# Transformer block with local attention, gated convolution and squared-ReLU MLP

A Trainium2 kernel in Tile, and a series of changes to it. Each change is traced through the code, then its result is given.

The kernel splits each fp32 operand of its large projections and attention products into a high and a low part, and sums partial products in PSUM. Attention runs pair by pair: `weave` interleaves score, transpose and value steps with the next pair's QKV matmuls, or with gate tiles for the last pair. Gate tiles 8 to 15 and the `wcnv` and up projections use a seven-product Strassen-Winograd scheme in `product`; gate tiles 0 to 7 and QKV have stages of their own, and the remaining projections use `plain`. `pin` chains every matmul in program order, while scalar, vector and DMA work follows tracked data dependences, and `gate` also ties some of it to the latest matmul. Tiles share a fixed number of slots per tag, so when all are taken a new tile waits until an earlier tile of its tag has had its last access.

## The inputs

The reference program's inputs, by name, type and shape:

~~~text
x: float32 [1, 1024, 1024]
norm1_g: float32 [1024]
w_in: float32 [1024, 6144]
q_norm_g: float32 [64]
k_norm_g: float32 [64]
rel_bias: float32 [16, 513]
conv_w: float32 [3, 1024]
conv_b: float32 [1024]
w_attn_proj: float32 [1024, 1024]
w_conv_proj: float32 [1024, 1024]
w_gate: float32 [1024, 2048]
b_gate: float32 [2048]
w_out: float32 [1024, 1024]
norm2_g: float32 [1024]
w_up: float32 [1024, 4096]
w_down: float32 [4096, 1024]
~~~

## The kernel

This version passes the check below.

~~~python
from contextlib import ExitStack
import concourse.bass as bass
import concourse.tile as tile
from concourse import mybir
from concourse._compat import with_exitstack
from concourse.masks import make_identity
F32 = mybir.dt.float32
F32R = mybir.dt.float32r
AF = mybir.ActivationFunctionType
ALU = mybir.AluOpType
AX = mybir.AxisListType
PSUM = bass.MemoryType.PSUM
DRAM = bass.MemoryType.DRAM
P = 128
S = 1024
D = 1024
NH = 16
DH = 64
FF = 4096
NT = S // P
ND = D // P
HC = 512
EPS = 1e-6
NEG = -1e30
C_BG = 0
C_CW = 16
C_CB = 40
C_GQ = 48
C_GK = 49
C_G1 = 50
C_G2 = 58
NSV = 66
@with_exitstack
def block_kernel(ctx, tc, x, xt, wqkv, wcnv, wgate, wcp, wap, wout, wup, wdown,
                 biasw, svec, out):
    nc = tc.nc
    const = ctx.enter_context(tc.tile_pool(name="const", bufs=1))
    dram = ctx.enter_context(tc.tile_pool(name="dram", bufs=1, space=DRAM))
    sv = const.tile([P, NSV], F32, name="sv")
    nc.scalar.dma_start(sv[:], svec)
    ident = const.tile([P, P], F32, name="ident")
    make_identity(nc, ident)
    ones = const.tile([P, P], F32, name="ones")
    nc.gpsimd.memset(ones[:], 1.0)
    nhalf = const.tile([P, 8], F32, name="nhalf")
    nc.gpsimd.memset(nhalf[:], -0.5)
    gq8 = const.tile([P, 1], F32, name="gq8")
    nc.vector.tensor_scalar(gq8[:], sv[:, C_GQ:C_GQ + 1], DH ** -0.5, None, op0=ALU.mult)
    last = [None]
    def pin(ins):
        if last[0] is not None:
            tc.add_manual_dep(ins.ins, last[0].ins.name, mybir.DependencyInfo(
                mybir.DependencyClass.NoSync, mybir.DependencyReason.DATA), reason="order")
        last[0] = ins
    def matmul(ps, lhsT, rhs, start, stop, chain=False):
        pin(nc.tensor.matmul(ps, lhsT, rhs, start=start, stop=stop, skip_group_check=chain))
    def transpose(o, i):
        pin(nc.tensor.transpose(o, i, ident[:]))
    def split(hi, lo, src):
        return (nc.scalar.copy(hi, src),
                nc.vector.tensor_tensor(lo, src, hi.bitcast(F32), op=ALU.subtract))
    def gate(ins):
        tc.add_manual_dep(ins.ins, last[0].ins.name, mybir.DependencyInfo(
            mybir.DependencyClass.NoSync, mybir.DependencyReason.DATA), reason="order")
        return ins
    def fetch_w(src, shape, name, pool=None):
        raw = (pool or wp[0]).tile([P] + shape, F32, name=f"r_{name}",
                                   tag="xn" if pool else "raw", bufs=2 if pool else wp[2])
        nc.sync.dma_start(raw[:], src)
        return raw
    def split_w(raw, name, gated=False):
        w = wp[0].tile([P, 2] + list(raw.shape[1:]), F32R, name=f"w_{name}", tag="w", bufs=wp[1])
        ins = split(w[:, 0], w[:, 1], raw[:])
        if gated:
            for i in ins:
                gate(i)
        return w
    def load_w(src, shape, name):
        return split_w(fetch_w(src, shape, name), name)
    def load_t(src, name):
        return [load_w(src[u], [4, P], f"{name}_{u}") for u in range(2)]
    def rstd(y, t, v):
        nc.gpsimd.tensor_tensor(y, v, nhalf[:, :v.shape[1]], op=ALU.pow)
        nc.gpsimd.tensor_tensor(t, y, y, op=ALU.mult)
        nc.gpsimd.tensor_tensor(t, t, v, op=ALU.mult)
    turn = [0]
    def bank(name):
        pool, tag = banks[turn[0] % len(banks)]
        turn[0] += 1
        return pool.tile([P, HC], F32, name=name, tag=tag)
    def t_stages(src, mov, evac, name, order=None):
        st = {}
        def load():
            st["w"] = load_t(src, name)
        def mm(c, kt):
            def go():
                if kt == 0:
                    st[c] = bank(f"ps_{name}_{c}")
                w = st["w"][kt % 2]
                for n, (i, j) in enumerate(((0, 0), (1, 0), (0, 1))):
                    matmul(st[c][:], w[:, i, kt // 2, :], mov[c][:, j, kt, :],
                           kt == 0 and n == 0, kt == ND - 1 and n == 2)
                if kt == ND - 1:
                    evac(c, st[c])
            return go
        return load, [[mm(c, kt) for kt in range(ND)] for c in range(2)]
    hpool = ExitStack()
    apool = hpool.enter_context(tc.tile_pool(name="apool", bufs=2))
    hT = [apool.tile([P, 2, ND, HC], F32R, name=f"hT{c}", tag="act") for c in range(2)]
    rr = const.tile([P, 2, NT], F32, name="rr")
    rb = const.tile([P, S], F32, name="rb")
    const.tile([P, 368], F32, name="pad")
    psm = ExitStack()
    psmm = psm.enter_context(tc.tile_pool(name="psmm", bufs=2, space=PSUM))
    banks = [(psmm, "mm")] * 2
    att = ExitStack()
    aws = ExitStack()
    aw = aws.enter_context(tc.tile_pool(name="aw", bufs=2))
    a1 = att.enter_context(tc.tile_pool(name="a1", bufs=2))
    wp = (aw, 6, 2)
    attp = ExitStack()
    pst = attp.enter_context(tc.tile_pool(name="pst", bufs=3, space=PSUM))
    pss = attp.enter_context(tc.tile_pool(name="pss", bufs=1, space=PSUM))
    psv = attp.enter_context(tc.tile_pool(name="psv", bufs=1, space=PSUM))
    aoD = [dram.tile([P, S], F32, name=f"aoD{p}") for p in range(NH // 2)]
    gD = [dram.tile([P, S], F32, name=f"gD{t}") for t in range(16)]
    mcD = [dram.tile([P, S], F32, name=f"mcD{t}") for t in range(ND)]
    yD = [dram.tile([P, S], F32, name=f"yD{t}") for t in range(ND)]
    mD = [dram.tile([P, S], F32, name=f"mD{t}") for t in range(ND)]
    x2D = [dram.tile([P, S], F32, name=f"x2D{t}") for t in range(ND)]
    h2D = [dram.tile([P, S], F32, name=f"h2D{t}") for t in range(ND)]
    uD = [dram.tile([P, S], F32, name=f"uD{t}") for t in range(FF // P)]
    def row_load(pool, st, parts=1, then=None):
        xg = pool.tile([P, ND, P], F32, name=f"xt{st}", tag="xt", bufs=4)
        n = ND // parts
        for i in range(parts):
            nc.sync.dma_start(xg[:, i * n:(i + 1) * n], xt[st, :, i * n:(i + 1) * n])
            if then:
                then(i)
        return xg
    def row_cut(xg, st, parts=1, gated=False, then=None):
        so = (st % 4) * P
        h = hT[st // 4]
        n = ND // parts
        for i in range(parts):
            k = slice(i * n, (i + 1) * n)
            g = sv[:, C_G1 + i * n:C_G1 + (i + 1) * n].unsqueeze(2).to_broadcast([P, n, P])
            ins = (nc.vector.tensor_tensor(xg[:, k], xg[:, k], g, op=ALU.mult),)
            ins += split(h[:, 0, k, so:so + P], h[:, 1, k, so:so + P], xg[:, k])
            if gated:
                for j in ins:
                    gate(j)
            if then:
                then(i)
    def row_scale(pool, sts):
        n, a = len(sts), sts[0]
        w = pool.tile([P, 4, 4], F32, name=f"rw{a}", tag="rw")
        ss, v, y, t = (w[:, i, :n] for i in range(4))
        for st in sts:
            xn = pool.tile([P, D], F32, name=f"xn{st}", tag="xn")
            nc.sync.dma_start(xn[:], x[st * P:(st + 1) * P, :])
            nc.scalar.activation(xn[:], xn[:], AF.Square, accum_out=w[:, 0, st - a:st - a + 1])
        nc.gpsimd.tensor_scalar(v, ss, 1.0 / D, EPS, op0=ALU.mult, op1=ALU.add)
        nc.gpsimd.tensor_scalar(rr[:, 1, a:a + n], v, EPS, None, op0=ALU.mult)
        rstd(y, t, v)
        nc.gpsimd.tensor_scalar(t, t, -0.5, 1.5, op0=ALU.mult, op1=ALU.add)
        nc.gpsimd.tensor_tensor(rr[:, 0, a:a + n], y, t, op=ALU.mult)
    biast = {}
    def load_bias(p, h):
        if p >= NH // 2:
            return
        bt = biast[p, h] = a1.tile([P, 5 * P], F32, name=f"b{p}_{h}", tag="bias")
        nc.sync.dma_start(bt[:], biasw[2 * p + h])
        nc.gpsimd.memset(bt[0:64, 576:640], NEG)
        nc.gpsimd.memset(bt[64:128, 0:64], NEG)
    PA = [slice(0, DH), slice(DH, P)]
    class Pair:
        pass
    def qkv_stages(p):
        c = Pair()
        c.qq, c.k2, c.qn = [None] * 2, [None] * 2, [None] * 2
        c.raw, c.ws = [None] * 4, [None] * 4
        def fetch(u, pool=None):
            c.raw[u] = fetch_w(wqkv[p, u], [2, 384], f"q{p}_{u}", pool)
        def cut(u, gated=True):
            c.ws[u] = split_w(c.raw[u], f"q{p}_{u}", gated)
        def mm(st, dt):
            hf, s4 = st // 4, st % 4
            def go():
                if st == 0 and dt == 0:
                    c.vt = a1.tile([P, NT, 2, 2, DH], F32R, name=f"vt{p}", tag="vt")
                if s4 == 0 and dt == 0:
                    c.qn[hf] = a1.tile([P, 4, 2, P], F32, name=f"qn{p}_{hf}", tag="qn")
                if dt == 0:
                    c.ps = bank(f"psq{p}_{st}")
                def mms(kt, ps, first, end):
                    for i, j in ps:
                        matmul(c.ps[:, :384], hT[hf][:, i, kt, s4 * P:(s4 + 1) * P],
                               c.ws[kt // 2][:, j, kt % 2, :], first and (i, j) == (0, 0),
                               end and (i, j) == (1, 0))
                if p == 0 and st == 0:
                    mms(dt, ((0, 0), (0, 1)), dt == 0, False)
                    if dt == ND - 1:
                        for kt in range(ND):
                            mms(kt, ((1, 0),), False, kt == ND - 1)
                else:
                    mms(dt, ((0, 0), (0, 1), (1, 0)), dt == 0, dt == ND - 1)
                if dt == ND - 1:
                    evac(st, c.ps)
            return go
        def evac(st, ps):
            hf, s4 = st // 4, st % 4
            qk = ps[:, 0:256].rearrange("p (a b) -> p a b", a=4)
            sq = aw.tile([P, 4, DH], F32, name=f"sq{p}_{st}", tag="sq")
            n = 2 if p == 0 else 1
            b, m = st % n, st - st % n
            if b == 0:
                c.qw = a1.tile([P, 3, 4 * n], F32, name=f"qw{p}_{st}", tag=f"qw{n}")
            w = c.qw
            ss, v, y = (w[:, i, 4 * b:4 * b + 4] for i in range(3))
            nc.scalar.square(sq[:], qk)
            nc.vector.tensor_reduce(ss, sq[:], axis=AX.X, op=ALU.add)
            nc.gpsimd.tensor_scalar(v, ss, 1.0 / DH, rr[:, 1, st:st + 1], op0=ALU.mult, op1=ALU.add)
            if b == n - 1:
                va, ya, ta = (w[:, i, :] for i in (1, 2, 0))
                rstd(ya, ta, va)
                nc.gpsimd.tensor_scalar(ta, ta, -0.5, 1.5, op0=ALU.mult, op1=ALU.add)
                nc.gpsimd.tensor_tensor(ya, ya, ta, op=ALU.mult)
            pv = ps[:, 256:384].rearrange("p (h d) -> p h d", h=2)
            vh, vl = c.vt[:, st, :, 0, :], c.vt[:, st, :, 1, :]
            r = rr[:, 0, st:st + 1]
            def values():
                gate(nc.scalar.activation(vh, pv, AF.Copy, scale=r))
                gate(nc.vector.scalar_tensor_tensor(vl, pv, r, vh.bitcast(F32),
                                                    op0=ALU.mult, op1=ALU.subtract))
            def normed():
                gate(nc.vector.tensor_tensor(
                    c.qn[hf][:, s4].rearrange("p a (h d) -> p (a h) d", h=2),
                    qk, y.unsqueeze(2).to_broadcast([P, 4, DH]), op=ALU.mult))
            later(VN[0], values)
            later(QN[0] + 8 * (n - 1 - b), normed)
        def tr_q(hf):
            def go():
                tq = pst.tile([P, HC], F32, name=f"tq{p}_{hf}", tag="tp")
                for s4 in range(4):
                    transpose(tq[:, s4 * P:(s4 + 1) * P], c.qn[hf][:, s4, 0, :])
                hl = a1.tile([P, 2, HC], F32R, name=f"qh{p}_{hf}", tag="qh", bufs=1)
                nc.scalar.activation(hl[:, 0], tq[:], AF.Copy, scale=gq8[:])
                nc.vector.scalar_tensor_tensor(hl[:, 1], tq[:], gq8[:], hl[:, 0].bitcast(F32),
                                               op0=ALU.mult, op1=ALU.subtract)
                c.qq[hf] = [a1.tile([P, 2, HC], F32R, name=f"q{t}{p}_{hf}", tag=f"q{t}")
                            for t in range(2)]
                for t in range(2):
                    for h in range(2):
                        for o in range(2):
                            nc.sync.dma_start(c.qq[hf][t][PA[o], h, :].bitcast(F32),
                                              hl[PA[h], t].bitcast(F32))
            return go
        def tr_k(hf):
            def go():
                tk = pst.tile([P, HC], F32, name=f"tk{p}_{hf}", tag="tp")
                for s4 in range(4):
                    transpose(tk[:, s4 * P:(s4 + 1) * P], c.qn[hf][:, s4, 1, :])
                kh = a1.tile([P, 2, HC], F32R, name=f"kh{p}_{hf}", tag="kh", bufs=1)
                gk = sv[:, C_GK:C_GK + 1]
                nc.scalar.activation(kh[:, 0], tk[:], AF.Copy, scale=gk)
                nc.vector.scalar_tensor_tensor(kh[:, 1], tk[:], gk, kh[:, 0].bitcast(F32),
                                               op0=ALU.mult, op1=ALU.subtract)
                k2 = c.k2[hf] = a1.tile([P, 2, HC], F32R, name=f"k2{p}_{hf}", tag="k2", bufs=3)
                for h in range(2):
                    for t in range(2):
                        nc.sync.dma_start(k2[PA[t], h, :].bitcast(F32), kh[PA[h], t].bitcast(F32))
            return go
        tiles = [[mm(st, dt) for dt in range(ND)] for st in range(NT)]
        return c, fetch, cut, tiles, [[tr_q(hf), tr_k(hf)] for hf in range(2)]
    def skip():
        pass
    def unit_stages(p, c, m, h):
        lo = slice(h * DH, h * DH + DH)
        pr = {}
        def scores(b):
            i = 2 * m + b
            k0, k1 = P * max(0, i - 4), P * (i + 1)
            w = k1 - k0
            qo = (i % 4) * P
            def go():
                sc = pss.tile([P, 2 * HC], F32, name=f"s{p}_{h}_{i}", tag="s")
                for f in range(2):
                    a, e = max(k0, f * HC), min(k1, (f + 1) * HC)
                    if a < e:
                        o = f * HC
                        for t in range(2):
                            matmul(sc[:, a:e], c.qq[i // 4][t][:, h, qo:qo + P],
                                   c.k2[f][:, h, a - o:e - o], t == 0, t == 1)
                pt = a2.tile([P, 5 * P], F32, name=f"p{p}_{h}_{i}", tag="pr", bufs=4)
                sm = a2.tile([P, 3], F32, name=f"sm{p}_{h}_{i}", tag="sm", bufs=4)
                pw = pt[:, :w]
                nc.vector.tensor_tensor_reduce(pw, sc[:, k0:k1], biast[p, h][:, 5 * P - w:], -1.0,
                                               3e38, ALU.add, ALU.min, sm[:, 0:1])
                nc.scalar.activation(pw, pw, AF.Exp, bias=sm[:, 0:1], scale=-1.0,
                                     accum_out=sm[:, 1:2])
                nc.vector.reciprocal(sm[:, 2:3], sm[:, 1:2])
                nc.vector.tensor_scalar(pw, pw, sm[:, 2:3], None, op0=ALU.mult)
                pr[b] = (pt, k0)
                if i == NT - 1:
                    load_bias(p + 1, h)
            return go
        j0 = max(0, 2 * m - 4)
        items = [(j, (0, 1)) for j in range(max(0, 2 * m - 3), 2 * m + 1)]
        if 2 * m - 4 >= 0:
            items.append((2 * m - 4, (0,)))
        items.append((2 * m + 1, (1,)))
        groups, n = [[]], 0
        for it in items:
            if n + len(it[1]) > 4:
                groups.append([])
                n = 0
            groups[-1].append(it)
            n += len(it[1])
        st = {"n": 0}
        def tr(g):
            def go():
                tp = pst.tile([P, HC], F32, name=f"tp{p}_{h}_{m}_{g}", tag="tp")
                n = 0
                for j, bs in groups[g]:
                    for b in bs:
                        src, k0 = pr[b]
                        transpose(tp[:, n * P:(n + 1) * P], src[:, j * P - k0:(j + 1) * P - k0])
                        n += 1
                pt = st[g] = a2.tile([P, 2, HC], F32R, name=f"pt{p}_{h}_{m}_{g}", tag="pt", bufs=3)
                split(pt[:, 0, :n * P], pt[:, 1, :n * P], tp[:, :n * P])
            return go
        def pv(g):
            def go():
                if g == 0:
                    st["av"] = psv.tile([P, 2 * P], F32, name=f"av{p}_{h}_{m}", tag="av")
                av, n = st["av"], 0
                for j, bs in groups[g]:
                    for t in range(2):
                        matmul(av[:, bs[0] * P:(bs[-1] + 1) * P],
                               c.vt[:, j, h].rearrange("p t d -> p (t d)"),
                               st[g][:, t, n * P:(n + len(bs)) * P],
                               st["n"] == 0, st["n"] == 2 * len(items) - 1)
                        st["n"] += 1
                    n += len(bs)
                if g == len(groups) - 1:
                    if m % 2 == 0 and h == 0:
                        c.ao = a2.tile([P, 4 * P], F32, name=f"ao{p}_{m}", tag="ao")
                    tm = a2.tile([DH, 2 * P], F32, name=f"tm{p}_{h}_{m}", tag="tm", bufs=1)
                    nc.scalar.copy(tm[:], av[DH:P, :])
                    nc.vector.tensor_tensor(c.ao[lo, (m % 2) * 2 * P:(m % 2 + 1) * 2 * P],
                                            av[0:DH, :], tm[:], op=ALU.add)
                    if m % 2 and h:
                        nc.sync.dma_start(aoD[p][:, (m // 2) * HC:(m // 2 + 1) * HC], c.ao[:])
            return go
        k = len(groups)
        ts = [tr(g) for g in range(k)] + [skip] * (3 - k)
        vs = [pv(g) for g in range(k)] + [skip] * (3 - k)
        return [scores(0), scores(1)], ts, vs
    now = [0]
    due = {}
    def later(n, f):
        due.setdefault(now[0] + n, []).append(f)
    def step():
        now[0] += 1
        for f in due.pop(now[0], []):
            f()
    def weave(main, fill):
        done = 0
        for n, f in enumerate(main):
            f()
            upto = len(fill) * (n + 1) // len(main)
            for g in fill[done:upto]:
                g()
            done = upto
            step()
    def plan_weights(fetch, cut):
        for n, u, f in ((18, 0, fetch), (18, 1, fetch), (24, 0, cut), (32, 1, cut),
                        (38, 2, fetch), (38, 3, fetch), (60, 2, cut), (62, 3, cut)):
            later(n, lambda f=f, u=u: f(u))
    QN, VN = [7], [9]
    pairs = [qkv_stages(p) for p in range(NH // 2)]
    cur, fetch, cut, tiles, trs = pairs[0]
    with tc.tile_pool(name="ln1", bufs=2) as ln1:
        xs = {0: row_load(ln1, 0, 2, lambda i: [fetch(u, None if i else ln1)
                                                for u in (2 * i, 2 * i + 1)])}
        xs[1] = row_load(ln1, 1)
        row_cut(xs[0], 0, 2, False, lambda i: [cut(u, False) for u in (2 * i, 2 * i + 1)])
        row_scale(ln1, [0])
        row_cut(xs[1], 1)
        xs[2] = row_load(ln1, 2)
        row_scale(ln1, [1, 2])
        xs[3] = row_load(ln1, 3)
        plan_weights(*pairs[1][1:3])
        banks = [(psmm, "mm")] * 2 + [(pst, "tp")] * 3 + [(psmm, "mm")] * 2 + [(psv, "av")]
        for st in range(NT):
            for n, f in enumerate(tiles[st]):
                f()
                if n == 0:
                    if st + 4 < NT:
                        xs[st + 4] = row_load(ln1, st + 4)
                    if st in (1, 3, 5):
                        row_scale(ln1, list(range(st + 2, min(st + 4, NT))))
                if n == 1 and st + 2 < NT:
                    row_cut(xs[st + 2], st + 2, 1, True)
                step()
            if st == 2:
                for h in range(2):
                    load_bias(0, h)
            if st == 5:
                for f in trs[0]:
                    f()
        QN[0], VN[0] = 5, 1
        turn[0] = 0
        banks = [(psmm, "mm")] * 2
    dg = [None]
    def diag(st):
        def go():
            if st == 0:
                dg[0] = a1.tile([P, NT, P], F32, name="dg", tag="qh", bufs=1)
            gate(nc.vector.tensor_scalar(dg[0][:, st, :], ident[:], rr[:, 0, st:st + 1], None,
                                         op0=ALU.mult))
        return go
    def spread_rows(c):
        def go():
            ps = pst.tile([P, HC], F32, name=f"rb{c}", tag="tp")
            for s4 in range(4):
                matmul(ps[:, s4 * P:(s4 + 1) * P], ones[:], dg[0][:, 4 * c + s4, :], True, True)
            nc.scalar.copy(rb[:, c * HC:(c + 1) * HC], ps[:])
        return go
    att2 = ExitStack()
    a2 = att2.enter_context(tc.tile_pool(name="a2", bufs=2, side="right"))
    def gate_parts(t):
        def ev(c, ps):
            g = aw.tile([P, HC], F32, name=f"gp{t}_{c}", tag="sq", bufs=2)
            nc.vector.tensor_tensor(g[:], ps[:], rb[:, c * HC:(c + 1) * HC], op=ALU.mult)
            nc.sync.dma_start(gD[t][:, c * HC:(c + 1) * HC], g[:])
        return t_stages(wgate[t // 2, 2 * (t % 2):2 * (t % 2) + 2], hT, ev, f"g{t}")
    def gate_stages(t):
        load, halves = gate_parts(t)
        halves[0][0] = (lambda f: lambda: (load(), f()))(halves[0][0])
        return halves[0] + halves[1]
    prev = None
    NG = 4
    for p in range(NH // 2):
        nxt = None
        if p + 1 < NH // 2:
            nxt, fetch, cut, tiles, ntrs = pairs[p + 1]
            if p + 2 < NH // 2:
                plan_weights(*pairs[p + 2][1:3])
            fl = sum(tiles, [])
            fill = (fl[:10] + trs[1][:1] + fl[10:14] + trs[1][1:] + fl[14:42] + ntrs[0][:1]
                    + fl[42:46] + ntrs[0][1:] + fl[46:])
            if p == 0:
                for st in range(NT):
                    fill.insert(fill.index(fl[20 + st]), diag(st))
                for c in range(2):
                    fill.insert(fill.index(fl[31 + 3 * c]), spread_rows(c))
        else:
            gs = sum([gate_stages(t) for t in range(NG)], [])
            fill = gs[:10] + trs[1][:1] + gs[10:14] + trs[1][1:] + gs[14:]
            ntrs = None
        main = []
        for m in range(4):
            for h in range(2):
                u = unit_stages(p, cur, m, h)
                if prev is not None:
                    t, v = prev[1], prev[2]
                    main += [u[0][0], t[0], t[1], u[0][1], t[2], v[0], v[1], v[2]]
                else:
                    main += [u[0][0], skip, skip, u[0][1]] + [skip] * 4
                prev = u
        if nxt is None:
            t, v = prev[1], prev[2]
            main += [t[0], t[1], v[0], t[2], v[1], v[2]]
        weave(main, fill)
        cur, trs = nxt, ntrs
    att2.close()
    attp.close()
    att.close()
    psm.close()
    ps8 = ctx.enter_context(tc.tile_pool(name="ps8", bufs=8, space=PSUM))
    banks = [(ps8, "x")]
    class Work:
        def __init__(self, name, e, stg, tt, side="right"):
            self.n = (e, stg, tt)
            self.pool = ctx.enter_context(tc.tile_pool(name=name, bufs=1, side=side))
        def e(self, name):
            return self.pool.tile([P, HC], F32, name=name, tag="e", bufs=self.n[0])
        def stg(self, name):
            return self.pool.tile([P, S], F32, name=name, tag="stg", bufs=self.n[1])
        def tt(self, name):
            return self.pool.tile([P, HC], F32, name=name, tag="tt", bufs=self.n[2])
    bw = Work("bw", 4, 3, 3)
    wk = ctx.enter_context(tc.tile_pool(name="wk", bufs=1, side="right"))
    jss = ExitStack()
    jsr = jss.enter_context(tc.tile_pool(name="jsr", bufs=1, side="right"))
    PROD = {1: ("a11", 0), 2: ("a12", 1), 3: ("s4", 2), 4: ("a22", 6), 5: ("s1", 3),
            6: ("s2", 4), 7: ("s3", 5)}
    ORDER = (1, 2, 6, 7, 5, 4, 3)
    def etile(name):
        return bw.e(name)
    def slot(pool, j, name, fetch):
        b = []
        for r in range(2):
            src = bw.stg(f"b{name}{j}_{r}")
            fetch(src[:], 2 * j + r)
            b.append([src[:, cols(c)] for c in range(2)])
        o = pool[0].tile([P, 7, 2, HC], F32R, name=f"o{name}{j}", tag=pool[1])
        def put(i, x):
            split(o[:, i, 0, :], o[:, i, 1, :], x)
        def minus(i, x, y):
            t = bw.tt(f"t{name}{j}_{i}")
            nc.vector.tensor_tensor(t[:], x, y, op=ALU.subtract)
            put(i, t[:])
            return t[:]
        put(0, b[0][0])
        t1 = minus(3, b[0][1], b[0][0])
        put(1, b[1][0])
        t2 = minus(4, b[1][1], t1)
        put(2, b[1][1])
        minus(5, b[1][1], b[0][1])
        minus(6, b[1][0], t2)
        return o
    def from_dram(tiles, first=0):
        return lambda dst, kt: nc.sync.dma_start(dst, tiles[first + kt][:])
    def cols(c):
        return slice(c * HC, (c + 1) * HC)
    def weights(src, name):
        a = {}
        for n, k in enumerate(("a11", "a12", "a21", "a22")):
            a[k] = fetch_w(src[n], [4, P], f"{name}_{k}")
        w = {i: split_w(a[PROD[i][0]], f"{name}_{i}") for i in (1, 2)}
        for k, x, y, op in (("s1", "a21", "a22", ALU.add), ("s2", "s1", "a11", ALU.subtract),
                            ("s3", "a11", "a21", ALU.subtract), ("s4", "a12", "s2", ALU.subtract)):
            if k in ("s1", "s2"):
                a[k] = wk.tile([P, 4, P], F32, name=f"{name}_{k}", tag="ss", bufs=2)
            else:
                a[k] = a[{"s3": "a21", "s4": "a12"}[k]]
            nc.vector.tensor_tensor(a[k][:], a[x][:], a[y][:], op=op)
        for i in ORDER[2:]:
            w[i] = split_w(a[PROD[i][0]], f"{name}_{i}")
        return w
    def mms(ps, w, o, i, j, start, stop, chain):
        x = o[j]
        for n, (u, v) in enumerate(((0, 0), (1, 0), (0, 1))):
            matmul(ps[:], w[i][:, u, j, :], x[:, PROD[i][1], v, :], start and n == 0,
                   stop and n == 2, chain)
    def snap(ps, name):
        e = etile(name)
        nc.scalar.copy(e[:], ps[:])
        return e
    def product(src, o, name, ev, wide=None, w=None):
        w = w or weights(src, name)
        if not wide:
            a = bank(f"pa_{name}")
            def whole(ps, i, start, stop):
                for j in range(4):
                    mms(ps, w, o, i, j, start and j == 0, stop and j == 3, True)
            whole(a, 1, True, True)
            if ev.sums:
                ev.add(0, 0, a, True, False)
            else:
                s1 = snap(a, f"s1_{name}")
            c = bank(f"pc_{name}")
            whole(c, 2, True, True)
            if ev.sums:
                ev.add(0, 0, c, False, True)
            else:
                ev.put(0, 0, c, s1)
            whole(a, 6, False, True)
            if ev.sums:
                ev.add(1, 0, a, True, False)
            else:
                u2 = snap(a, f"u2_{name}")
            b = bank(f"pb_{name}")
            whole(b, 7, True, True)
            if ev.sums:
                ev.add(1, 1, b, True, False)
            else:
                s7 = snap(b, f"s7_{name}")
            whole(a, 5, False, True)
            if ev.sums:
                ev.add(1, 1, a, False, True)
            else:
                ev.put(1, 1, a, s7)
            whole(b, 4, False, True)
            if ev.sums:
                ev.add(1, 0, b, False, True)
            else:
                ev.put(1, 0, b, u2)
            whole(a, 3, False, True)
            if ev.sums:
                ev.add(0, 1, a, True, True)
            else:
                ev.put(0, 1, a, None)
            return
        ps = {}
        for n, j in enumerate(wide):
            for i in ORDER:
                if n == 0:
                    ps[i] = bank(f"p{i}_{name}")
                mms(ps[i], w, o, i, j, n == 0, n == 3, False)
        s1 = snap(ps[1], f"s1_{name}")
        u2, u4 = etile(f"u2_{name}"), etile(f"u4_{name}")
        nc.vector.tensor_tensor(u2[:], ps[6][:], s1[:], op=ALU.add)
        if ev.sums:
            ev.add(0, 0, ps[2], True, False)
            ev.add(0, 0, s1, False, True)
        else:
            ev.put(0, 0, ps[2], s1)
        nc.vector.tensor_tensor(u4[:], ps[5][:], u2[:], op=ALU.add)
        nc.vector.tensor_tensor(u2[:], ps[7][:], u2[:], op=ALU.add)
        if not ev.sums:
            v = etile(f"u5_{name}")
            nc.vector.tensor_tensor(v[:], ps[7][:], u4[:], op=ALU.add)
        for (r, cc), p, e in (((0, 1), 3, u4), ((1, 0), 4, u2)):
            if ev.sums:
                ev.add(r, cc, ps[p], True, False)
                ev.add(r, cc, e, False, True)
            else:
                ev.put(r, cc, ps[p], e)
        if ev.sums:
            ev.add(1, 1, ps[7], True, False)
            ev.add(1, 1, u4, False, True)
        else:
            ev.put(1, 1, None, v)
    class Put:
        sums = False
        def __init__(self, put):
            self.put = put
    class Add:
        sums = True
        def __init__(self, add):
            self.add = add
    def total(ps, e):
        if ps is None or e is None:
            return ps or e
        nc.vector.tensor_tensor(e[:], ps[:], e[:], op=ALU.add)
        return e
    def times(out, ps, e, x):
        v = total(ps, e)
        nc.vector.tensor_tensor(out, v[:], x, op=ALU.mult)
    def value(out, ps, e):
        if ps is None or e is None:
            nc.scalar.copy(out, (ps or e)[:])
        else:
            nc.vector.tensor_tensor(out, ps[:], e[:], op=ALU.add)
    def phase(jobs, o, leave, first, half=None, then=None):
        for n, (src, name, ev) in enumerate(jobs):
            product(src, o, name, ev, (0, 1, 2, 3) if n == 0 else
                    leave if n == len(jobs) - 1 else None, None if n else first)
            if n == half:
                then()
    def fetch_h(d, kt):
        nc.sync.dma_start(d.rearrange("p (s q) -> p s q", s=NT),
                          xt[:, :, kt, :].rearrange("s p q -> p s q"))
        nc.vector.scalar_tensor_tensor(d, d, sv[:, C_G1 + kt:C_G1 + kt + 1], rb[:],
                                       op0=ALU.mult, op1=ALU.mult)
    ho = [None] * 4
    ho[0] = slot((jsr, "js"), 0, "h", fetch_h)
    gst = {t: gate_parts(t) for t in range(NG, 8)}
    for t in range(NG, 5):
        gst[t][0]()
        for f in gst[t][1][0] + gst[t][1][1]:
            f()
    for t in range(5, 8):
        gst[t][0]()
    wp = (wk, 9, 5)
    first = weights(wgate[4], "g4")
    for c in range(2):
        for t in range(5, 8):
            for f in gst[t][1][c]:
                f()
        ho[c + 1] = slot((apool, "act"), c + 1, "h", fetch_h)
    aws.close()
    jls = ExitStack()
    jsl = jls.enter_context(tc.tile_pool(name="jsl", bufs=1))
    ho[3] = slot((jsl, "js"), 3, "h", fetch_h)
    def gate_job(i):
        def put(r, c, ps, e):
            g = total(ps, e)
            if g is ps:
                g = snap(ps, f"gp{i}_{r}{c}")
            nc.sync.dma_start(gD[2 * i + r][:, cols(c)], g[:])
        return wgate[i], f"g{i}", Put(put)
    cvs = ExitStack()
    cv = cvs.enter_context(tc.tile_pool(name="cv", bufs=1))
    def conv_jobs(i):
        st = {}
        def put_c(r, c, ps, e):
            if "u" not in st:
                st["u"] = cv.tile([P, 2, S + 2], F32, name=f"u{i}", tag="u")
                nc.gpsimd.memset(st["u"][:, :, 0:2], 0.0)
            value(st["u"][:, r, 2 + c * HC:2 + (c + 1) * HC], ps, e)
        def put_x(r, c, ps, e):
            u = st["u"][:, r, 2 + c * HC:2 + (c + 1) * HC]
            times(u, ps, e, u)
            st["n"] = st.get("n", 0) + 1
            if st["n"] == 4:
                y = st["y"] = cv.tile([P, 2, S], F32, name=f"y{i}", tag="y")
                for q in range(2):
                    t = 2 * i + q
                    cw = [sv[:, C_CW + 8 * n + t:C_CW + 8 * n + t + 1] for n in range(3)]
                    nc.scalar.activation(y[:, q], st["u"][:, q, 2:], AF.Identity, scale=cw[2],
                                         bias=sv[:, C_CB + t:C_CB + t + 1])
                    for n in (1, 0):
                        nc.vector.scalar_tensor_tensor(y[:, q], st["u"][:, q, n:n + S], cw[n],
                                                       y[:, q], op0=ALU.mult, op1=ALU.add)
        def put_b(r, c, ps, e):
            y = st["y"][:, r, cols(c)]
            times(y, ps, e, y)
            nc.sync.dma_start(yD[2 * i + r][:, cols(c)], y)
        return [(wcnv[k, i], f"{n}{i}", Put(f))
                for k, n, f in ((1, "c", put_c), (2, "x", put_x), (0, "b", put_b))]
    jobs = [gate_job(4)] + sum([conv_jobs(i) for i in range(4)], [])
    jobs += [gate_job(i) for i in range(5, 8)]
    phase(jobs, ho, (0, 3, 1, 2), first)
    cvs.close()
    jls.close()
    hpool.close()
    jss.close()
    nw = ctx.enter_context(tc.tile_pool(name="nw", bufs=1))
    ssq = nw.tile([P, S], F32, name="ssq")
    sp = nw.tile([P, S], F32, name="sp")
    def ktile(pool, name):
        return pool.tile([P, 2, S], F32R, name=name, tag="kt", bufs=8)
    def ktiles(pool, name, tiles, first=0):
        out = []
        for k in range(ND):
            src = bw.stg(f"b{name}{k}")
            nc.sync.dma_start(src[:], tiles[first + k][:])
            o = ktile(pool, f"{name}{k}")
            split(o[:, 0, :], o[:, 1, :], src[:])
            out.append(o)
        return out
    def plain(src, o, name, ev, lead=3, then=None):
        def group(ts, outer):
            w = {}
            for t in ts:
                w[t] = [load_w(src[t // 2, 2 * (t % 2) + u], [4, P], f"{name}{t}_{u}")
                        for u in range(2)]
                if callable(ops[0]):
                    ops[0] = ops[0]()
            ps = {}
            o = ops[0]
            def mm(t, c, kt):
                if kt == 0:
                    ps[t, c] = bank(f"ps_{name}{t}_{c}")
                for n, (i, v) in enumerate(((0, 0), (1, 0), (0, 1))):
                    matmul(ps[t, c][:], w[t][kt % 2][:, i, kt // 2, :], o[kt][:, v, cols(c)],
                           kt == 0 and n == 0, kt == ND - 1 and n == 2)
                if kt == ND - 1:
                    ev(t, c, ps[t, c])
            if outer:
                for kt in range(ND):
                    for t in ts:
                        for c in range(2):
                            mm(t, c, kt)
            else:
                for t in ts:
                    for c in range(2):
                        for kt in range(ND):
                            mm(t, c, kt)
        ops = [o]
        group(list(range(lead)), True)
        if then:
            then()
        for t in range(lead, ND):
            group([t], t == ND - 1)
    kas, kbs = ExitStack(), ExitStack()
    kta = kas.enter_context(tc.tile_pool(name="kta", bufs=1, side="right"))
    ktb = kbs.enter_context(tc.tile_pool(name="ktb", bufs=1))
    def gate_of(t, c):
        g = bw.e(f"gl{t}_{c}")
        nc.sync.dma_start(g[:], gD[t][:, cols(c)])
        nc.scalar.activation(g[:], g[:], AF.Sigmoid, bias=sv[:, C_BG + t:C_BG + t + 1])
        return g
    ak = []
    def row_factor():
        gate(nc.vector.tensor_scalar(sp[:], rb[:], 1.0, None, op0=ALU.add))
        gate(nc.vector.reciprocal(sp[:], sp[:]))
        gate(nc.vector.tensor_tensor(sp[:], sp[:], rb[:], op=ALU.mult))
    def ev_cp(t, c, ps):
        if t == 5 and c:
            row_factor()
        g = gate_of(ND + t, c)
        nc.vector.tensor_tensor(g[:], ps[:], g[:], op=ALU.mult)
        nc.sync.dma_start(mcD[t][:, cols(c)], g[:])
    plain(wcp, lambda: ktiles(kta, "yk", yD), "cp", ev_cp, 1,
          lambda: ak.extend(ktiles(ktb, "ak", aoD)))
    mk = [None] * ND
    def ev_ap(t, c, ps):
        if c == 0:
            mk[t] = ktile(kta, f"mk{t}")
        g = gate_of(t, c)
        mc = bw.stg(f"mc{t}_{c}")[:, :HC]
        nc.sync.dma_start(mc, mcD[t][:, cols(c)])
        nc.vector.tensor_tensor(g[:], ps[:], g[:], op=ALU.mult)
        nc.vector.tensor_tensor(g[:], g[:], mc, op=ALU.add)
        split(mk[t][:, 0, cols(c)], mk[t][:, 1, cols(c)], g[:])
    plain(wap, ak, "ap", ev_ap)
    kbs.close()
    jls = ExitStack()
    jul = jls.enter_context(tc.tile_pool(name="jul", bufs=2))
    xos = ExitStack()
    xo = xos.enter_context(tc.tile_pool(name="xo", bufs=4))
    h2o = [None] * 4
    def ev_out(t, c, ps):
        a = xo.tile([P, HC], F32, name=f"x{t}_{c}", tag="x")
        nc.sync.dma_start(a.rearrange("p (s q) -> p s q", s=4),
                          xt[4 * c:4 * c + 4, :, t, :].rearrange("s p q -> p s q"))
        nc.vector.tensor_tensor(a[:], ps[:], a[:], op=ALU.add)
        nc.sync.dma_start(x2D[t][:, cols(c)], a[:])
        h = bw.e(f"h{t}_{c}")
        nc.vector.scalar_tensor_tensor(h[:], a[:], sv[:, C_G2 + t:C_G2 + t + 1],
                                       sp[:, cols(c)], op0=ALU.mult, op1=ALU.mult)
        nc.sync.dma_start(h2D[t][:, cols(c)], h[:])
        if t == 0:
            nc.scalar.square(ssq[:, cols(c)], a[:])
        else:
            nc.scalar.square(a[:], a[:])
            nc.vector.tensor_tensor(ssq[:, cols(c)], ssq[:, cols(c)], a[:], op=ALU.add)
        if c == 1 and t in (1, 3):
            h2o[t // 2] = slot((jul, "js"), t // 2, "n", from_dram(h2D))
    plain(wout, mk, "o", ev_out)
    first = weights(wup[0], "u0")
    xos.close()
    kas.close()
    jrs = ExitStack()
    jur = jrs.enter_context(tc.tile_pool(name="jur", bufs=2, side="right"))
    for j in range(2, 4):
        h2o[j] = slot((jur, "js"), j, "n", from_dram(h2D))
    def up_job(i):
        def put(r, c, ps, e):
            t = 2 * i + r
            e = total(ps, e)
            if e is ps:
                e = snap(ps, f"ur{t}_{c}")
            nc.vector.scalar_tensor_tensor(e[:], e[:], 0.0, e[:], op0=ALU.max, op1=ALU.mult)
            nc.sync.dma_start(uD[t][:, cols(c)], e[:])
        return wup[i], f"u{i}", Put(put)
    ms = rb
    def mean_square():
        for c in range(2):
            ps = bank(f"ss2_{c}")
            matmul(ps[:], ones[:], ssq[:, cols(c)], True, True)
            m = ms[:, cols(c)]
            nc.vector.tensor_scalar(m, ps[:], 1.0 / D, EPS, op0=ALU.mult, op1=ALU.add)
            for _ in range(2):
                nc.vector.tensor_tensor(m, m, sp[:, cols(c)], op=ALU.mult)
            nc.vector.reciprocal(m, m)
    phase([up_job(i) for i in range(16)], h2o, (1, 2, 3, 0), first, 7, mean_square)
    jls.close()
    jrs.close()
    ktd = ctx.enter_context(tc.tile_pool(name="ktd", bufs=1, side="right"))
    acc = [[None] * 2 for _ in range(ND)]
    def ktile(pool, name):
        return pool.tile([P, 2, S], F32R, name=name, tag="kt", bufs=NKD)
    NKD = 12
    accp = ctx.enter_context(tc.tile_pool(name="accp", bufs=1))
    acc = [accp.tile([P, S], F32, name=f"acc{t}") for t in range(ND)]
    for k in range(4):
        def uk(k=k):
            return ktiles(ktd, f"uk{k}_", uD, 8 * k)
        def ev_d(t, c, ps):
            a = acc[t][:, cols(c)]
            if k == 0:
                nc.scalar.copy(a, ps[:])
            else:
                nc.vector.tensor_tensor(a, ps[:], a, op=ALU.add)
            if k == 3:
                x2 = bw.e(f"xr{t}_{c}")
                nc.sync.dma_start(x2[:], x2D[t][:, cols(c)])
                nc.vector.tensor_tensor(a, a, ms[:, cols(c)], op=ALU.mult)
                nc.vector.tensor_tensor(a, a, x2[:], op=ALU.add)
                nc.sync.dma_start(out[t * P:(t + 1) * P, cols(c)], a)
        plain(wdown[k], uk if k == 0 else uk(), f"d{k}_", ev_d, 3 if k else 1)
def _layout(inputs):
    import numpy as np
    g = {k: np.asarray(v) for k, v in inputs.items()}
    c = np.ascontiguousarray
    w_in = g["w_in"]
    w = w_in[:, :3072].reshape(4, 2, P, 3, 8, P).transpose(4, 0, 2, 1, 3, 5)
    wqkv = c(w).reshape(8, 4, P, 2, 384)
    def pairs(a):
        n = a.shape[1] // 256
        return c(a.reshape(4, 2, P, n, 2, P).transpose(3, 4, 1, 2, 0, 5)).reshape(n, 4, P, 4, P)
    wcnv = np.stack([pairs(w_in[:, 3072 + 1024 * i:4096 + 1024 * i]) for i in range(3)])
    wdown = np.stack([pairs(g["w_down"][1024 * i:1024 * i + 1024]) for i in range(4)])
    xt = c(g["x"][0].reshape(8, P, 8, P).transpose(0, 3, 2, 1))
    idx = np.clip(np.arange(P)[:, None] - np.arange(5 * P)[None, :] + 512, -256, 256) + 256
    biasw = c(g["rel_bias"][:, idx])
    sv = np.concatenate([
        g["b_gate"].reshape(16, P).T,
        g["conv_w"].reshape(24, P).T,
        g["conv_b"].reshape(8, P).T,
        np.tile(g["q_norm_g"], 2)[:, None],
        np.tile(g["k_norm_g"], 2)[:, None],
        g["norm1_g"].reshape(8, P).T,
        g["norm2_g"].reshape(8, P).T], axis=1)
    return {
        "x": c(g["x"][0]), "xt": xt, "wqkv": wqkv, "wcnv": c(wcnv), "wgate": pairs(g["w_gate"]),
        "wcp": pairs(g["w_conv_proj"]), "wap": pairs(g["w_attn_proj"]),
        "wout": pairs(g["w_out"]), "wup": pairs(g["w_up"]), "wdown": c(wdown),
        "biasw": biasw, "svec": c(sv),
    }
def kernel(**inputs):
    import concourse.bacc as _bacc
    from concourse.bass_utils import run_bass_kernel_spmd as _run
    nc = _bacc.Bacc("TRN2", target_bir_lowering=False, num_devices=1,
                     dynamic_dma_scratch_size=1024)
    arrays, args = {}, []
    for name, a in _layout(inputs).items():
        arrays[f"in_{name}_dram"] = a
        args.append(nc.dram_tensor(f"in_{name}_dram", a.shape, mybir.dt.from_np(a.dtype),
                                   kind="ExternalInput").ap())
    args.append(nc.dram_tensor("out_0_dram", (D, S), F32, kind="ExternalOutput").ap())
    with tile.TileContext(nc) as tc:
        block_kernel(tc, *args)
    r = _run(nc, [arrays], core_ids=[0])
    import numpy as np
    return np.ascontiguousarray(r.results[0]["out_0_dram"].T)[None]
~~~

## The check

Each version is built for the chip and then run in the instruction-level simulator with its race detector on. The run must end, and the outputs must be finite and agree with the reference within bounds. A version can fail by a data race (a PSUM bank conflict among them), a semaphore race, a deadlock, NaN or inf, wrong values, a read of memory that it has not written, or a refusal by the build. The simulator fills memory that was never written with NaN and refuses most reads of bytes that still belong to an earlier tile. Tile gives a tile its slot at its first write; tiles of one tag take their slots in the order in which the code first writes them, while other ready work may be reordered; a deadlock over slots is found when the kernel is built.

## Change 1, to the kernel above

~~~diff
--- before.py
+++ after.py
@@ -441,7 +441,7 @@
         halves[0][0] = (lambda f: lambda: (load(), f()))(halves[0][0])
         return halves[0] + halves[1]
     prev = None
-    NG = 4
+    NG = 5
     for p in range(NH // 2):
         nxt = None
         if p + 1 < NH // 2:
@@ -491,7 +491,7 @@
             return self.pool.tile([P, S], F32, name=name, tag="stg", bufs=self.n[1])
         def tt(self, name):
             return self.pool.tile([P, HC], F32, name=name, tag="tt", bufs=self.n[2])
-    bw = Work("bw", 4, 3, 3)
+    bw = Work("bw", 4, 2, 3)
     wk = ctx.enter_context(tc.tile_pool(name="wk", bufs=1, side="right"))
     jss = ExitStack()
     jsr = jss.enter_context(tc.tile_pool(name="jsr", bufs=1, side="right"))
@@ -660,16 +660,12 @@
     ho = [None] * 4
     ho[0] = slot((jsr, "js"), 0, "h", fetch_h)
     gst = {t: gate_parts(t) for t in range(NG, 8)}
-    for t in range(NG, 5):
+    for t in range(NG, 8):
         gst[t][0]()
-        for f in gst[t][1][0] + gst[t][1][1]:
-            f()
-    for t in range(5, 8):
-        gst[t][0]()
-    wp = (wk, 9, 5)
+    wp = (wk, 7, 5)
     first = weights(wgate[4], "g4")
     for c in range(2):
-        for t in range(5, 8):
+        for t in range(NG, 8):
             for f in gst[t][1][c]:
                 f()
         ho[c + 1] = slot((apool, "act"), c + 1, "h", fetch_h)
@@ -736,13 +732,11 @@
         return out
     def plain(src, o, name, ev, lead=3, then=None):
         def group(ts, outer):
-            w = {}
-            for t in ts:
-                w[t] = [load_w(src[t // 2, 2 * (t % 2) + u], [4, P], f"{name}{t}_{u}")
-                        for u in range(2)]
-                if callable(ops[0]):
-                    ops[0] = ops[0]()
+            w = {t: [load_w(src[t // 2, 2 * (t % 2) + u], [4, P], f"{name}{t}_{u}")
+                     for u in range(2)] for t in ts}
             ps = {}
+            if callable(ops[0]):
+                ops[0] = ops[0]()
             o = ops[0]
             def mm(t, c, kt):
                 if kt == 0:
@@ -777,13 +771,7 @@
         nc.scalar.activation(g[:], g[:], AF.Sigmoid, bias=sv[:, C_BG + t:C_BG + t + 1])
         return g
     ak = []
-    def row_factor():
-        gate(nc.vector.tensor_scalar(sp[:], rb[:], 1.0, None, op0=ALU.add))
-        gate(nc.vector.reciprocal(sp[:], sp[:]))
-        gate(nc.vector.tensor_tensor(sp[:], sp[:], rb[:], op=ALU.mult))
     def ev_cp(t, c, ps):
-        if t == 5 and c:
-            row_factor()
         g = gate_of(ND + t, c)
         nc.vector.tensor_tensor(g[:], ps[:], g[:], op=ALU.mult)
         nc.sync.dma_start(mcD[t][:, cols(c)], g[:])
@@ -800,6 +788,9 @@
         nc.vector.tensor_tensor(g[:], g[:], mc, op=ALU.add)
         split(mk[t][:, 0, cols(c)], mk[t][:, 1, cols(c)], g[:])
     plain(wap, ak, "ap", ev_ap)
+    nc.vector.tensor_scalar(sp[:], rb[:], 1.0, None, op0=ALU.add)
+    nc.vector.reciprocal(sp[:], sp[:])
+    nc.vector.tensor_tensor(sp[:], sp[:], rb[:], op=ALU.mult)
     kbs.close()
     jls = ExitStack()
     jul = jls.enter_context(tc.tile_pool(name="jul", bufs=2))
@@ -850,7 +841,7 @@
             for _ in range(2):
                 nc.vector.tensor_tensor(m, m, sp[:, cols(c)], op=ALU.mult)
             nc.vector.reciprocal(m, m)
-    phase([up_job(i) for i in range(16)], h2o, (1, 2, 3, 0), first, 7, mean_square)
+    phase([up_job(i) for i in range(16)], h2o, (2, 3, 0, 1), first, 7, mean_square)
     jls.close()
     jrs.close()
     ktd = ctx.enter_context(tc.tile_pool(name="ktd", bufs=1, side="right"))
@@ -875,7 +866,7 @@
                 nc.vector.tensor_tensor(a, a, ms[:, cols(c)], op=ALU.mult)
                 nc.vector.tensor_tensor(a, a, x2[:], op=ALU.add)
                 nc.sync.dma_start(out[t * P:(t + 1) * P, cols(c)], a)
-        plain(wdown[k], uk if k == 0 else uk(), f"d{k}_", ev_d, 3 if k else 1)
+        plain(wdown[k], uk if k == 0 else uk(), f"d{k}_", ev_d, 3 if k else 2)
 def _layout(inputs):
     import numpy as np
     g = {k: np.asarray(v) for k, v in inputs.items()}
~~~

The change moves gate tile 4 into the attention weave, trims `stg` to two slots and `wk`'s `w` to seven, moves the `sp` computation after `plain(wap, ...)`, and reorders loads, `leave` and the `wdown` lead. Two things are to be checked: whether seven `w` and two `stg` slots free up in the order `weights`, `slot` and `plain` claim them, and whether `sp` is complete before `ev_out` reads it.

`weights` writes its seven `w` tiles in the order 1, 2, 6, 7, 5, 4, 3, and a narrow `product` calls `whole` in the same order, so slots free up in the order the next job claims them. A wide job holds exactly seven, `plain` with a lead of 3 holds six, and the `wdown` lead of 2 holds four. In the last weave tile 4 loads after tile 3 has run both halves, and `fill` has 82 entries against 70 in `main`, so `trs[1]` runs in iterations 9 and 13, after the last deferred `normed` at iteration 3 and before the scores of `m = 2` at entry 32. `gst` covers tiles 5 to 7, six tiles for `aw`'s six slots. Matmuls are pinned, and none needs a later job's weights.

`slot` holds two `stg` tiles until its last `minus` calls; `ktiles` and `ev_ap` need one per step. The writes of `ho[c + 1]` wait for half `c` of the gate tiles, whose evacuation uses `aw`'s `sq`, not `stg`.

The three `sp` lines stand before `plain(wout, mk, "o", ev_out)` and are now the only writers of `sp`. `rb` is first overwritten in `mean_square`, further down. The read-after-write dependence on `sp` holds every `ev_out` read until the final multiply. The new `leave` still names each `j` once.

Verdict: it passes the check.

Result: the version passed the check.

## Change 2, to the kernel above

~~~diff
--- before.py
+++ after.py
@@ -660,16 +660,12 @@
     ho = [None] * 4
     ho[0] = slot((jsr, "js"), 0, "h", fetch_h)
     gst = {t: gate_parts(t) for t in range(NG, 8)}
-    for t in range(NG, 5):
-        gst[t][0]()
-        for f in gst[t][1][0] + gst[t][1][1]:
-            f()
-    for t in range(5, 8):
+    for t in range(NG, 8):
         gst[t][0]()
     wp = (wk, 9, 5)
     first = weights(wgate[4], "g4")
     for c in range(2):
-        for t in range(5, 8):
+        for t in range(NG, 8):
             for f in gst[t][1][c]:
                 f()
         ho[c + 1] = slot((apool, "act"), c + 1, "h", fetch_h)
~~~

The change drops the separate pass over gate tile 4 and puts that tile into the loops that load all remaining gate weights first and then run them half by half. Two things are to be checked: whether every `w` tile loaded by `gst` can get one of `aw`'s six slots under the pinned matmul order, and whether `hT[c]` is free when `ho[c + 1]` is first written.

With `NG = 4` the load loop calls `gst[t][0]()` for tiles 4, 5, 6 and 7. Each call makes two `w` tiles while `wp` is still `(aw, 6, 2)`, so eight tiles are asked of six slots before any of these gate matmuls is written. Tiles 4 to 6 fill all six, and the first `w` tile of tile 7 needs a seventh.

A slot opens only after the last access to its tile. `mm` picks `st["w"][kt % 2]` in both halves, so tile 4's weights are read until half `c = 1` of tile 4. The loop writes half 0 of tiles 4, 5, 6, 7 first, and `pin` chains matmuls in that order. Half 1 of tile 4 therefore waits for half 0 of tile 7, which reads tile 7's weights at `kt == 0`. Those wait for a slot held by tile 4: six held, none released, and the circle is closed.

`hT[0]` is also read by half 0 of tile 7, so it never becomes free, and `ho[1]` cannot obtain an `act` slot.

Verdict: it deadlocks.

Result: the version deadlocked.

~~~text
DeadlockException: Deadlock detected!
Tile w_g7_0_7026 (needed by I-7027, InstTensorCopy from kernel.py::60) is waiting for a slot of tag 'w' of pool 'aw' (bufs=6); all of that tag's slots are held by w_g4_0_6996, w_g4_1_7001, w_g5_0_7006, w_g5_1_7011, w_g6_0_7016, w_g6_1_7021.
Tile bh2_1_7325 (needed by I-7326, InstDMACopy from kernel.py::656) is waiting for a slot of tag 'stg' of pool 'bw' (bufs=3); all of that tag's slots are held by bh1_0_7181, bh1_1_7184, bh2_0_7322.
Tile oh1_7187 (needed by I-7188, InstTensorCopy from kernel.py::60) is waiting for a slot of tag 'act' of pool 'apool' (bufs=2); all of that tag's slots are held by hT0_76, hT1_77.
[cut]
~~~

## Change 3, to the kernel above

~~~diff
--- before.py
+++ after.py
@@ -787,7 +787,7 @@
         g = gate_of(ND + t, c)
         nc.vector.tensor_tensor(g[:], ps[:], g[:], op=ALU.mult)
         nc.sync.dma_start(mcD[t][:, cols(c)], g[:])
-    plain(wcp, lambda: ktiles(kta, "yk", yD), "cp", ev_cp, 1,
+    plain(wcp, lambda: ktiles(kta, "yk", yD), "cp", ev_cp, 2,
           lambda: ak.extend(ktiles(ktb, "ak", aoD)))
     mk = [None] * ND
     def ev_ap(t, c, ps):
~~~

The change raises the lead of the `wcp` projection from one output tile to two, so two tiles' matmuls are interleaved over `kt` before `ak` is loaded. Two things are to be checked: whether the second tile's `w` and `raw` slots can be obtained with its loads written after the `yk` tiles, and whether the four accumulators opened by `bank` each get a free `ps8` slot.

In `group`, tile 0's two `load_w` calls come first, then `ops[0]()` writes the eight `yk` tiles, then tile 1's two loads follow. `wk` has nine `w` slots. The last gate job holds seven and tile 0 takes two, so tile 1's pair takes slots given up by that job. Its matmuls stand earlier in the pinned chain and read only `w` and `ho` tiles. Each `raw` tile is read by two `split` instructions, and five slots cover the four loads. The `yk` tiles use `stg` and `kta`'s eight `kt` slots, so no wait runs back to `w`.

With `kt` outermost, `bank` opens four accumulators at `kt == 0`, and their sums end at `kt == 7`. `ps8` has eight slots. The gate job's seven banks drain through four `e` tiles, which is what `bw` holds, without needing anything from `wcp`. Each accumulator is `[P, HC]` fp32, one 2 KiB bank. The Trainium skill's PSUM page says a group's first matmul clears only its own bank's bits, so interleaving the four groups keeps every partial sum.

Verdict: it passes the check.

Result: the version passed the check.

## Change 4, on top of change 1

~~~diff
--- before.py
+++ after.py
@@ -775,7 +775,7 @@
         g = gate_of(ND + t, c)
         nc.vector.tensor_tensor(g[:], ps[:], g[:], op=ALU.mult)
         nc.sync.dma_start(mcD[t][:, cols(c)], g[:])
-    plain(wcp, lambda: ktiles(kta, "yk", yD), "cp", ev_cp, 1,
+    plain(wcp, lambda: ktiles(kta, "yk", yD), "cp", ev_cp, 2,
           lambda: ak.extend(ktiles(ktb, "ak", aoD)))
     mk = [None] * ND
     def ev_ap(t, c, ps):
@@ -841,7 +841,7 @@
             for _ in range(2):
                 nc.vector.tensor_tensor(m, m, sp[:, cols(c)], op=ALU.mult)
             nc.vector.reciprocal(m, m)
-    phase([up_job(i) for i in range(16)], h2o, (2, 3, 0, 1), first, 7, mean_square)
+    phase([up_job(i) for i in range(16)], h2o, (1, 2, 3, 0), first, 7, mean_square)
     jls.close()
     jrs.close()
     ktd = ctx.enter_context(tc.tile_pool(name="ktd", bufs=1, side="right"))
~~~

The change raises the `wcp` lead from one output tile to two and makes the last up-projection job consume `h2o` in the order 1, 2, 3, 0. Two things are to be checked: whether four `w` tiles loaded ahead of `yk` find slots among `wk`'s seven, and whether the last job's new release order lets `ktd` and `accp` take over the space of `jur` and `jul`.

`group` in the version it starts from fills the whole `w` dictionary before `ops[0]()`, so a lead of 2 writes four `w` tiles ahead of `yk`. The last gate job is wide and holds all seven slots. Its final pass over `j` reads products 1, 2, 6, 7, 5, 4, 3, and the four new tiles take the first slots freed. Those matmuls are pinned earlier and need nothing of `wcp`. Four `raw` tiles fit five slots, and `yk` claims no `w` slot.

`leave` as `(1, 2, 3, 0)` names each `j` once, with `start` at `n == 0` and `stop` at `n == 3`, so every sum is whole. `h2o[1]` is given up first and `h2o[0]` last. `ktd` (12 tiles of 8 KiB) and `accp` (8 of 4 KiB) open after both closes, and their first writes wait for the reads of the `h2o` bytes they cover. The last job reads `w` and `h2o` and drains through `e`, never `ktd` or `accp`, so the wait runs one way. With `const`, `nw`, `bw` and `wk` they total about 207 of 224 KiB.

Verdict: it passes the check.

Result: the version passed the check.

## Change 5, to the kernel above

~~~diff
--- before.py
+++ after.py
@@ -660,11 +660,7 @@
     ho = [None] * 4
     ho[0] = slot((jsr, "js"), 0, "h", fetch_h)
     gst = {t: gate_parts(t) for t in range(NG, 8)}
-    for t in range(NG, 5):
-        gst[t][0]()
-        for f in gst[t][1][0] + gst[t][1][1]:
-            f()
-    for t in range(5, 8):
+    for t in range(NG, 8):
         gst[t][0]()
     wp = (wk, 9, 5)
     first = weights(wgate[4], "g4")
~~~

The change replaces the separate load-and-compute pass for gate tile 4 with a load in the shared loop, leaving the half-by-half compute loop at `range(5, 8)`. Two things are to be checked: whether the eight `w` tiles loaded there can pass through `aw`'s six slots, and whether every `gD` tile that `gate_of` reads has been written.

The load loop now runs over tiles 4 to 7 and makes eight `w` tiles in `aw`, which has six slots. Tile 4's closures in `gst[4][1]` are called by no loop, so its two `w` tiles are touched only by the two instructions of `split`. They are released once the low part is written. The six tiles of gate tiles 5, 6 and 7 then stay live until their half 1, and the load side does not block.

The writers of `gD` are these: the last pair's weave covers `range(NG)`, tiles 0 to 3; the compute loop `for t in range(5, 8)` covers 5 to 7; `gate_job(i)` for `i` from 4 to 7 covers 8 to 15. `gD[4]` has no writer.

`ev_ap` calls `gate_of(t, c)` for every `t` from 0 to 7. At `t = 4` its `nc.sync.dma_start(g[:], gD[t][:, cols(c)])` reads 128 by 512 elements of never-written DRAM, which the simulator holds as NaN. On a chip the sigmoid would take whatever bytes that DRAM held, so the gate would be wrong there too.

Verdict: it produces NaN or inf.

Result: the version produced NaN or inf.

~~~text
NonfiniteError: gD4_111 has 65536 nan elements, 100%
~~~
